# A change to a kernel

A Trainium2 kernel in Tile. Each change is traced through the code before it is run; then its result is given, and at the end why.

## The inputs

From the reference program:

~~~python
D_MODEL = 2048
BATCH = 1
SEQ = 256
DEPTH = 1
DEC_BATCH = 8
DEC_SEQ = 1
PAST_LEN = 256
PAGE_SIZE = 128
W_A = 2048
N_A_GROUPS = 8
A_GROUP = W_A // N_A_GROUPS
CHUNK = 128
W_B = 2048
N_B_BLOCKS = 16
B_BLOCK = W_B // N_B_BLOCKS
CONV_W = 4
C_RG = 8.0
N_HEADS = 16
HEAD_DIM = 128
N_KV = 4
N_IDX_HEADS = 16
IDX_DIM = 64
TOPK_MAX = 256
QBLOCK = 128
N_BRANCH = 3
EPS = 1e-6
SPLIT_SIZES = (W_A, W_A, W_A, W_B, W_B, N_HEADS * HEAD_DIM, N_KV * HEAD_DIM, N_KV * HEAD_DIM, N_IDX_HEADS * IDX_DIM, IDX_DIM, N_IDX_HEADS, N_HEADS * HEAD_DIM, N_BRANCH * D_MODEL)
N_IN = sum(SPLIT_SIZES)
kernel_name = 'hybrid_gmlp_rglru_dsa_decode_step'
_drawn_inputs = setup_inputs
def setup_inputs(seed: int = 0) -> dict:
    kit = iter(jax.random.split(jax.random.key(seed), 40))
    f32 = jnp.float32
    def nrm(shape, s=1.0):
        return jax.random.normal(next(kit), shape, f32) * s
    n_pages = PAST_LEN // PAGE_SIZE
    n_phys = (DEC_BATCH * n_pages * 5) // 4
    a_c = jax.random.uniform(next(kit), (DEPTH, W_B), f32, 0.9, 0.999)
    p = a_c ** (1.0 / C_RG)
    perm = jax.random.permutation(next(kit), n_phys)
    return {
        'x_prompt': nrm((BATCH, SEQ, D_MODEL)),
        'x_sample': nrm((DEC_BATCH, DEC_SEQ, D_MODEL)),
        'c_prompt': nrm((BATCH, D_MODEL)),
        'c_sample': nrm((DEC_BATCH, D_MODEL)),
        'cache_k': nrm((DEPTH, n_phys, PAGE_SIZE, N_KV, HEAD_DIM)),
        'cache_v': nrm((DEPTH, n_phys, PAGE_SIZE, N_KV, HEAD_DIM)),
        'cache_kidx': nrm((DEPTH, n_phys, PAGE_SIZE, IDX_DIM)),
        'state_conv': nrm((DEPTH, DEC_BATCH, CONV_W - 1, W_B)),
        'state_h': nrm((DEPTH, DEC_BATCH, W_B), 0.5),
        'page_table': perm[:DEC_BATCH * n_pages].reshape(DEC_BATCH, n_pages).astype(jnp.int32),
        'w_mod': nrm((DEPTH, D_MODEL, 3 * D_MODEL), 0.5 * D_MODEL ** -0.5),
        'b_mod': nrm((DEPTH, 3 * D_MODEL), 0.01),
        'g_pre': 1.0 + nrm((DEPTH, D_MODEL), 0.02),
        'w_in': nrm((DEPTH, D_MODEL, N_IN), D_MODEL ** -0.5),
        'g_v': 1.0 + nrm((DEPTH, W_A), 0.02),
        'w_s': nrm((DEPTH, N_A_GROUPS, CHUNK, CHUNK), CHUNK ** -0.5),
        'b_s': nrm((DEPTH, N_A_GROUPS, CHUNK), 0.01),
        'w_conv': nrm((DEPTH, CONV_W, W_B), CONV_W ** -0.5),
        'b_conv': nrm((DEPTH, W_B), 0.01),
        'w_rg_a': nrm((DEPTH, N_B_BLOCKS, B_BLOCK, B_BLOCK), B_BLOCK ** -0.5),
        'b_rg_a': nrm((DEPTH, W_B), 0.01),
        'w_rg_x': nrm((DEPTH, N_B_BLOCKS, B_BLOCK, B_BLOCK), B_BLOCK ** -0.5),
        'b_rg_x': nrm((DEPTH, W_B), 0.01),
        'lam': jnp.log(p) - jnp.log1p(-p),
        'w_pa': nrm((DEPTH, W_A, D_MODEL), W_A ** -0.5),
        'w_pb': nrm((DEPTH, W_B, D_MODEL), W_B ** -0.5),
        'w_pc': nrm((DEPTH, N_HEADS * HEAD_DIM, D_MODEL), (N_HEADS * HEAD_DIM) ** -0.5),
        'w_out': nrm((DEPTH, D_MODEL, D_MODEL), D_MODEL ** -0.5),
        'g_post': 1.0 + nrm((DEPTH, D_MODEL), 0.02),
    }
def setup_inputs(seed=0):
    import zlib
    import numpy as np
    out = dict(_drawn_inputs(seed))
    spreads = {}
    factors = {'g_pre': 2.709,
     'g_v': 7.583,
     'b_s': 8.0,
     'b_rg_a': 37.181,
     'b_rg_x': 26.454,
     'g_post': 23.345,
     'b_conv': 3.097}
    for name, (base, spread) in spreads.items():
        noise = np.random.default_rng([zlib.crc32(name.encode()), seed]).standard_normal(out[name].shape)
        drawn = base * np.exp(spread * noise) if base else spread * noise
        out[name] = jnp.asarray(drawn.astype(out[name].dtype))
    for name, factor in factors.items():
        out[name] = (out[name] * factor).astype(out[name].dtype)
    return out
~~~

## The kernel

This version passes the check below. Parts that the changes do not touch are left out, as marked.

~~~python
from collections import defaultdict
from contextlib import ExitStack
import concourse.bass as bass
import concourse.tile as tile
from concourse import mybir
from concourse._compat import with_exitstack
F32 = mybir.dt.float32
F32R = mybir.dt.float32r
I32 = mybir.dt.int32
AF = mybir.ActivationFunctionType
OP = mybir.AluOpType
PSUM = bass.MemoryType.PSUM
P = 128
D = 2048
KB = D // P
NP = 256
NS = 8
T = NP + NS
PAGES = 2
N_PHYS = 20
KEYS = 257
EPS = 1e-6
FILL = -3.0e38
TAKEN = -3.4e38
MASKED = -1.0e30
TOPK = 64
SCALE = 128.0 ** -0.5
U, VA, ZA, XB, ZB, Q, K, V, QI, KI, WI, ZC, GM = (
    0, 2048, 4096, 6144, 8192, 10240, 12288, 12800, 13312, 14336, 14400, 14416, 16464)
ORDER = [("ki", 0)]
ORDER += [("k", j) for j in range(4)] + [("v", j) for j in range(4)] + [("qi", j) for j in range(8)]
ORDER += [("va", j) for j in range(KB)] + [("q", j) for j in range(KB)] + [("zc", j) for j in range(KB)]
ORDER += [x for j in range(KB) for x in (("g2", j), ("pc", j))]
ORDER += [x for j in range(KB) for x in (("u", j), ("za", j))]
ORDER += [x for j in range(KB) for x in (("g0", j), ("pa", j))]
ORDER += [x for j in range(KB) for x in (("xb", j), ("zb", j), ("g1", j - 1)) if x[1] >= 0]
ORDER += [("g1", KB - 1)] + [("pb", j) for j in range(KB)] + [("out", j) for j in range(KB)]
EARLY = 32
PIECES = [(0, 1), (1, 1), (2, 2), (4, 4), (8, 4), (12, 4)]
FOLLOW = [[(0, 0, 1), (8, 0, 1), (16, 0, 1)],
          [(0, 1, 1), (24, 0, 2), (8, 1, 1), (28, 0, 2), (16, 1, 1)]]
FOLLOW += [[(j, k0, nk) for j in range(0, EARLY, 8 // nk)] for k0, nk in PIECES[2:]]
GATES = [(0, 8), (8, 8)]
NRAW = 6
AHEAD = 2
NEAR = 60
CUT = 2
MOD_BY = 22
BATCH = [1, 2, 2, 4, 4, 4, 4, 4]
def _mods():
    out, off = [], 0
    for width in [256 * nk for _, nk in PIECES] + [128 * nk for _, nk in GATES]:
        per = max(1, 1024 // width)
        out.append([])
        for k in range(0, KB, per):
            out[-1].append((width, list(range(k, k + per)), off))
            off += width * per * P
    return out
MODS = _mods()
def _stream():
    items, n = [("m", 0, i) for i in range(len(MODS[0]))], 0
    for q, units in enumerate(FOLLOW):
        ms = [("m", q + 1, i) for i in range(len(MODS[q + 1]))] if q + 1 < len(PIECES) else []
        done = 0
        for x, (j, k0, nk) in enumerate(units):
            while done < len(ms) and (x == 2 if q == 0 else done * MOD_BY * len(units) <= x * EARLY * len(ms)):
                items.append(ms[done])
                done += 1
            items.append(("w", n, [(t, k0, nk) for t in range(j, j + 8 // nk)]))
            n += 1
        assert done == len(ms)
    gate = [("m", q, i) for q in range(len(PIECES), len(MODS)) for i in range(len(MODS[q]))]
    units = 0
    for j in range(EARLY, len(ORDER)):
        for k0 in (0, 8):
            items.append(("w", n, [(j, k0, 8)]))
            n += 1
            if gate and ORDER[j][0] in ("u", "za", "g0", "pa"):
                if units % 16 in (2, 4, 6, 8):
                    items.append(gate.pop(0))
                units += 1
    assert not gate
    return items
STREAM = _stream()
C_GPRE, C_GV, C_GPOST, C_BMOD, C_BCONV, C_WCONV, C_BA, C_BX, C_LAM, C_SH, C_SC, C_END = (
    0, 16, 32, 48, 96, 112, 176, 192, 208, 224, 352, 736)
class Tasks:
    def __init__(self):
        self.at = defaultdict(list)
        self.now = 0
    def spawn(self, gen, delay=1):
        self.at[self.now + delay].append(gen)
    def run(self):
        for gen in self.at.pop(self.now, []):
            d = next(gen, None)
            if d is not None:
                self.at[self.now + d].append(gen)
        self.now += 1
    def drain(self):
        while self.at:
            self.run()
@with_exitstack
def trunk_kernel(ctx: ExitStack, tc: tile.TileContext, a: dict, o: dict):
    nc = tc.nc
    act, dve, pool, pe, sp = nc.scalar, nc.vector, nc.gpsimd, nc.tensor, nc.sync
    const = ctx.enter_context(tc.tile_pool(name="const", bufs=1))
    big = ctx.enter_context(tc.tile_pool(name="big", bufs=6))
    wpool = ctx.enter_context(tc.tile_pool(name="wpool", bufs=1))
    work = ctx.enter_context(tc.tile_pool(name="work", bufs=1))
    ps = ctx.enter_context(tc.tile_pool(name="ps", bufs=1, space=PSUM))
    phase = ExitStack()
    ctx.enter_context(tc.manual_schedule())
    def slot(name, dt=F32, shape=(P, KB, T)):
        return big.tile(list(shape), dt, name=name, tag="big")
    def w(name, n=T, dt=F32):
        return work.tile([P, n], dt, name=name, tag="w", bufs=12)
    def acc(name):
        return ps.tile([P, 512], F32, name=name, tag="acc", bufs=3)
    def pss(name):
        return ps.tile([P, 512], F32, name=name, tag="s", bufs=3)
    def pst(name):
        return ps.tile([P, 512], F32, name=name, tag="t", bufs=2)
    copy = lambda out, x, scale=1.0: act.activation(out, x, AF.Copy, scale=scale)
    mul = lambda out, x, y: dve.tensor_tensor(out, x, y, OP.mult)
    add = lambda out, x, y: dve.tensor_tensor(out, x, y, OP.add)
# ... lines 126 to 128 left out
    ct = const.tile([P, KB, 9], F32, name="ct")
    sp.dma_start(ct.rearrange("p k r -> p (k r)"), a["cT"])
    par = const.tile([P, C_END], F32, name="par")
    cpad = const.tile([P, KB, 32], F32, name="cpad")
    pool.memset(cpad, 0.0)
    ones = const.tile([P, P], F32, name="ones")
    dve.memset(ones, 1.0)
    warm = pst("warm")
    for _ in range(40):
        pe.matmul(warm[:, 0:P], ones, ones, start=True, stop=True)
    jp = w("jp", P, I32)
    pool.iota(jp, pattern=[[1, P]], base=0, channel_multiplier=-1)
    ident = const.tile([P, P], F32, name="ident")
    dve.tensor_scalar(ident, jp, 0.0, None, op0=OP.is_equal)
    def prm(c, k, n=1):
        return par[:, c + k:c + k + n]
    mA = const.tile([P, KB, 9], F32, name="mA")
    mB = const.tile([P, KB, 9], F32, name="mB")
    mG = const.tile([P, KB, 9], F32, name="mG")
    bsc1 = const.tile([P, KB], F32, name="bsc1")
    hb = const.tile([P, 2 * KB], F32, name="hb")
    sqacc = const.tile([P, T], F32, name="sqacc")
    vsr = const.tile([P, KB, NS], F32, name="vsr")
    rowc = const.tile([P, 16], F32, name="rowc")
    xs = const.tile([P, KB, NS], F32, name="xs")
# ... lines 154 to 160 left out
    cp = phase.enter_context(tc.tile_pool(name="attn", bufs=1))
    def ctile(name, shape, dt=F32, bufs=1):
        return cp.tile(list(shape), dt, name=name, tag=name, bufs=bufs)
# ... lines 164 to 170 left out
    rep = ctile("rep", [16, NS, 16])
    dve.tensor_copy(rep, ident[0:16, None, 0:16].to_broadcast([16, NS, 16]))
    blk = ctile("blk", [P, NS])
    dve.memset(blk, 1.0)
# ... lines 175 to 182 left out
    items = STREAM
    m0 = len(MODS[0])
    RAW = {}
    S = {}
    rawx = slot("rawx", shape=(P, 4, 8 * P))
    free = {"w": [wpool.tile([P, 8 * P], F32, name=f"raw{n}") for n in range(NRAW)],
            "m": [wpool.tile([P, 8 * P], F32, name=f"rawm{n}") for n in range(4)]}
    extra = [rawx[:, n, :] for n in range(4)]
    free["m"] += extra
    lent = max(i for i, it in enumerate(items) if it[0] == "m" and it[1] < len(PIECES))
    ahead = {x: [i for i, it in enumerate(items) if it[0] == x] for x in "wm"}
    resting, units = [], [0]
    def next_load(now):
        while resting and resting[0][0] < now:
            r = resting.pop(0)[1]
            if ahead["m"] and (ahead["m"][0] <= lent or not any(r is x for x in extra)):
                free["m"].append(r)
        if ahead["m"] and ahead["m"][0] > lent:
            free["m"] = [x for x in free["m"] if not any(x is y for y in extra)]
        return min((ahead[x][0] for x in "wm" if ahead[x] and free[x]), default=None)
    def load(i):
        it = items[i]
        ahead[it[0]].pop(0)
        r = RAW[i] = free[it[0]].pop(0)
        if it[0] == "m":
            width, ks, off = MODS[it[1]][it[2]]
            n = width * len(ks)
            sp.dma_start(r[:, :n], bass.AP(tensor=a["wmod"].tensor, offset=off, ap=[[n, P], [1, n]]))
        else:
            sp.dma_start(r, a["wall"][it[1]])
    def used(i):
        r = RAW.pop(i)
        if items[i][0] == "m":
            resting.append((units[0], r))
        else:
            free["w"].append(r)
        return r
    NEAR = 60
    SPLIT = {}
    n_split = [0]
    todo = []
    def split_plan(n=AHEAD):
        if ahead["w"] and ahead["w"][0] <= NEAR:
            n = min(n, 1)
        while len(SPLIT) <= n:
            i = n_split[0]
            if i < len(items) and items[i][0] == "m":
                n_split[0] += 1
                continue
            if i not in RAW:
                return
            n_split[0] += 1
            wh = wpool.tile([P, 8 * P], F32R, name="wh", tag="wh", bufs=AHEAD + 1)
            wl = wpool.tile([P, 8 * P], F32R, name="wl", tag="wl", bufs=AHEAD + 1)
            SPLIT[i] = (wh, wl)
            m = 8 * P // CUT
            todo.extend((i, wh, wl, slice(c, c + m)) for c in range(0, 8 * P, m))
    def split_high(n=0):
        i, wh, _, c = todo[n]
        copy(wh[:, c], RAW[i][:, c])
    def split_low():
        i, wh, wl, c = todo.pop(0)
        sub(wl[:, c], RAW[i][:, c], f32(wh[:, c]))
        if c.stop == 8 * P:
            used(i)
    def split_some(n=None):
        for _ in range(len(todo) if n is None else min(n, len(todo))):
            split_high()
            split_low()
    def rstd(out, x, more=None):
        n = out.shape[1]
        v, t = w("nv")[:, 0:n], w("nt")[:, 0:n]
        dve.tensor_scalar(v, x, 1.0 / D, EPS, op0=OP.mult, op1=OP.add)
        if more is not None:
            stt(v, more, 1.0 / D, v, OP.mult, OP.add)
        act.activation(out, v, AF.Sqrt)
        dve.reciprocal(out, out)
        mul(t, out, out)
        stt(t, t, -0.5, v, OP.mult, OP.mult)
        stt(out, t, 1.5, out, OP.add, OP.mult)
    def rstd_rows(sums):
        p = pss("rsP")
        for c, lo in enumerate((0, P, T - P)):
            for i, x in enumerate(sums):
                pe.matmul(p[:, c:c + 1], x[:, lo:lo + P], ones[:, 0:1], start=i == 0, stop=i == len(sums) - 1,
                          skip_group_check=True)
        r, dg = w("rr")[:, 0:3], w("dg")
        rstd(r, p[:, 0:3])
        dve.tensor_scalar(dg[:, 0:P], ident, r[:, 0:1], None, op0=OP.mult)
        dve.tensor_scalar(dg[:, P:NP], ident, r[:, 1:2], None, op0=OP.mult)
        dve.tensor_scalar(dg[:, NP:T], ident[:, P - NS:P], r[:, 2:3], None, op0=OP.mult)
        yield
        p = pss("rbP")
        pe.matmul(p[:, 0:T], ones, dg, start=True, stop=True)
        yield p[:, 0:T]
    xr = slot("xr")
    for i in range(4):
        sp.dma_start(xr[:, 4 * i:4 * i + 4, :], a["xT"][:, 4 * i:4 * i + 4, :])
    while (i := next_load(0)) is not None:
        load(i)
        if i == 1:
            sp.dma_start(par[:, 0:C_SH], a["par"][:, 0:C_SH])
    sp.dma_start(par[:, C_SH:C_END], a["par"][:, C_SH:C_END])
    sp.dma_start(pti, bass.AP(tensor=a["pt"].tensor, offset=0, ap=[[0, P], [1, 16]]))
    act.activation(w("warm")[:, 0:1], ones[:, 0:1], AF.Sqrt)
    sums = [sqacc, w("sqacc2")]
    for k in range(KB):
        s = w("xsq")
        act.activation(sums[k] if k < 2 else s, xr[:, k, :], AF.Square)
        if k > 1:
            add(sums[k % 2], sums[k % 2], s)
    def norm_x():
        add(sqacc, sums[0], sums[1])
        rows = rstd_rows([sqacc])
        next(rows)
        yield
        S["r"] = next(rows)
        yield
        copy(sqacc, S["r"])
        S["r"] = sqacc
    norm = norm_x()
    pool.tensor_copy(xs, xr[:, :, NP:T])
    dve.tensor_scalar(bsc1, prm(C_BMOD, KB, KB), 1.0, None, op0=OP.add)
    dve.tensor_scalar(hb, prm(C_BA, 0, 2 * KB), 0.5, None, op0=OP.mult)
    hh = slot("hh", F32R)
    hl = slot("hl", F32R)
    part = [slot("part0"), slot("part1")]
    tasks = Tasks()
    MOD = {}
    held = []
    done_h = set()
    def groups_of(q):
        width = MODS[q][0][0]
        groups = min(4, width // P)
        return groups, width // groups
    def mod_products(q, m, r):
        width, ks, _ = MODS[q][m]
        groups, n = groups_of(q)
        if m == 0:
            MOD[q] = pst("pmod")
        for x, k in enumerate(ks):
            for g in range(groups):
                c = x * width + g * n
                pe.matmul(MOD[q][32 * g:32 * g + 32, 0:n], cpad[:, k, :], r[:, c:c + n],
                          start=k == 0, stop=k == KB - 1, skip_group_check=True)
    def mod_item(i):
        _, q, m = items[i]
        held.append(i)
        if len(held) < BATCH[q]:
            return
        for x in held:
            mod_products(q, items[x][2], used(x))
        held.clear()
        if m == len(MODS[q]) - 1:
            if q == 0:
                piece = mod_piece(q)
                next(piece)
                next(norm)
                split_plan(0)
                split_high(0)
                for _ in piece:
                    pass
                for n in range(1, CUT):
                    split_high(n)
                for n in range(CUT):
                    split_low()
                next(norm, None)
            elif q < len(PIECES):
                tasks.spawn(mod_piece(q), 0)
                if q == len(PIECES) - 1:
                    tasks.spawn(gather_kix(), 0)
            else:
                tasks.spawn(mod_gate(q - len(PIECES)), 1)
    def mod_turn(q, ms):
        groups, n = groups_of(q)
        r = 32 * groups
        pt = pss("modT")
        for b in range(n // P):
            pe.transpose(pt[:, b * P:b * P + r], ms[0:r, b * P:(b + 1) * P], ident[0:r, 0:r])
        return pt[:, 0:n].rearrange("p (b g r) -> p b g r", b=n // P, g=4)
    def mod_rows(q):
        groups, n = groups_of(q)
        ms = w("ms")
        copy(ms[0:32 * groups, 0:n], MOD.pop(q)[0:32 * groups, 0:n])
        return ms
    def by_k(x, g):
        return x.rearrange("p (g b) r -> p b g r", g=g)
    def by_k1(x, g):
        b = x.shape[1] // g
        return x.rearrange("p (g b) -> p b g", g=g)[:, :, :, None].to_broadcast([P, b, g, 9])
    def mod_piece(q):
        k0, nk = PIECES[q]
        ms = mod_rows(q)
        yield 1
        pt = mod_turn(q, ms)
        ks = slice(k0, k0 + nk)
        g = groups_of(q)[0] // 2
        add(by_k(mB[:, ks, :], g), pt[:, :, 0:g, 0:9], by_k1(prm(C_BMOD, k0, nk), g))
        add(by_k(mA[:, ks, :], g), pt[:, :, g:2 * g, 0:9], by_k1(bsc1[:, ks], g))
        mul(mA[:, ks, :], mA[:, ks, :], prm(C_GPRE, k0, nk)[:, :, None].to_broadcast([P, nk, 9]))
        r = S["r"]
        ts, samples = {}, w("hsm")[:, 0:nk * NS].rearrange("p (k b) -> p k b", k=nk)
        for k in range(k0, k0 + nk + 1):
            if k < k0 + nk:
                t = ts[k] = w("h_")
                stt(t[:, 0:NP], xr[:, k, 0:NP], mA[:, k, 0:1], r[:, 0:NP], OP.mult, OP.mult)
                act.activation(hh[:, k, 0:NP], t[:, 0:NP], AF.Identity, bias=mB[:, k, 0:1])
                if k == k0:
                    mul(samples, xr[:, ks, NP:T], mA[:, ks, 1:9])
                    mul(samples, samples, r[:, None, NP:T].to_broadcast([P, nk, NS]))
                    add(samples, samples, mB[:, ks, 1:9])
                    copy(hh[:, ks, NP:T], samples)
            if k > k0:
                stt(hl[:, k - 1, 0:NP], ts[k - 1][:, 0:NP], mB[:, k - 1, 0:1], f32(hh[:, k - 1, 0:NP]), OP.add,
                    OP.subtract)
                if k == k0 + 1:
                    sub(hl[:, ks, NP:T], samples, f32(hh[:, ks, NP:T]))
                done_h.add(k - 1)
            yield 1
    def mod_gate(q):
        k0, nk = GATES[q]
        ms = mod_rows(len(PIECES) + q)
        yield 1
        pt = mod_turn(len(PIECES) + q, ms)
        ks = slice(k0, k0 + nk)
        add(by_k(mG[:, ks, :], 4), pt[:, :, :, 0:9], by_k1(prm(C_BMOD, 2 * KB + k0, nk), 4))
        mul(mG[:, ks, :], mG[:, ks, :], prm(C_GPOST, k0, nk)[:, :, None].to_broadcast([P, nk, 9]))
    def gather_kix():
        S["pages"] = nc.values_load_multi_w_load_instructions(
            pti[0:1, :], engines=[mybir.EngineType.SP], min_val=0, max_val=N_PHYS - 1,
            skip_runtime_bounds_check_because="a page table holds pages of the caches")[1]
        kix = S["kix"] = slot("kix", shape=(P, NS, KEYS))
        for i in range(NS * PAGES):
            b, g = divmod(i, PAGES)
            sp.dma_start(kix[:, b, g * P:(g + 1) * P], a["cidx"][bass.ds(S["pages"][i] * P, P), :])
            yield 1
    kT = ctile("kT", [P, 4, T])
# ... lines 420 to 431 left out
    def at(name, n=384, bufs=4):
        return cp.tile([P, n], F32, name=name, tag="at", bufs=bufs)
    def post_ki(j, src):
        copy(wiT, src[0:16])
        copy(kiT[64:P, :], src[64:P])
        sp.dma_start(kiT[0:64, :], kiT[64:P, :])
        act.dma_start(o["ki"], kiT[64:P, :])
# ... lines 439 to 441 left out
        for c in range(2):
            pe.transpose(p[:, c * 16:c * 16 + 16], wiT[:, c * P:(c + 1) * P], ident[0:16, 0:16])
        pe.matmul(p[:, 32:32 + NS], rep.rearrange("p b h -> p (b h)"), wiT[:, NP:T], start=True, stop=True,
                  skip_group_check=True)
        dve.tensor_scalar(wn.rearrange("p c h -> p (c h)"), p[:, 0:32], 1.0 / 32, None, op0=OP.mult)
        stt(wsel, p[:, 32:32 + NS], 1.0 / 32, blk, OP.mult, OP.mult)
        yield 2
        copy(kih, kiT[:, 0:NP])
        sub(kil, kiT[:, 0:NP], f32(kih))
        pool.tensor_copy(S["kix"][0:64, :, 256], kiT[0:64, NP:T])
    def post_k(j, src):
        copy(kT[:, j, :], src)
        if j == 3:
            act.dma_start(o["k"], kT)
        return
        yield
    def post_v(j, src):
        vt = w("vt")
        copy(vt, src)
        act.dma_start(o["v"][j], vt)
        yield 1
        p = pst("vP")
        for c in range(2):
            pe.transpose(p[:, c * P:(c + 1) * P], vt[:, c * P:(c + 1) * P], ident)
        pe.transpose(p[0:NS, 256:384], vt[:, NP:T], ident)
        dve.tensor_copy(vn[:, :, j * P:(j + 1) * P], p[:, 0:256].rearrange("p (c d) -> p c d", c=2))
        dve.tensor_copy(vs8[:, j * P:(j + 1) * P], p[0:NS, 256:384])
        if j == 3:
            yield 2
            p = pst("vsP")
            pe.matmul(p, sel.rearrange("b c r -> b (c r)"), vs8, start=True, stop=True)
            copy(vsb, p)
    def post_qi(j, src):
        qs = src[:, NP:T].rearrange("p (c s) -> p c s", c=4)
# ... lines 476 to 480 left out
        for e in range(2):
            h, g = slice(64 * e, 64 * e + 64), slice(64 - 64 * e, P - 64 * e)
            copy(qq[e][h], src[h, 0:NP])
            pool.tensor_tensor(qq[e][g], src[h, 0:NP], f32(qq[e][h]), OP.subtract)
        yield 2
        lg = [pss("lgP") for _ in range(2)]
        for e in range(2):
            for lo, hi in ((0, P), (P, NP)):
                for x in (kih, kil):
                    pe.matmul(lg[e][:, lo:lo + hi], qq[e][:, lo:hi], x[:, 0:hi], start=x is kih, stop=x is kil,
                              skip_group_check=True)
        for e in range(2):
            r = at("relu")
            act.activation(r, lg[e][:, 0:384], AF.Relu)
            hd = 2 * j + e
            for c, (lo, hi) in enumerate(((0, P), (P, 384))):
                if hd == 0:
                    dve.tensor_scalar(score[:, lo:hi], r[:, lo:hi], wn[:, c, 0:1], None, op0=OP.mult)
                else:
                    stt(score[:, lo:hi], r[:, lo:hi], wn[:, c, hd:hd + 1], score[:, lo:hi], OP.mult, OP.add)
        if j == 7:
            tasks.spawn(top_k(), 1)
    def causal(x, fill):
        pool.affine_select(x[:, 0:P], x[:, 0:P], [[-1, P]], OP.is_ge, fill, base=0, channel_multiplier=1)
        pool.affine_select(x[:, P:384], x[:, P:384], [[-1, NP]], OP.is_ge, fill, base=P, channel_multiplier=1)
    def top_k():
        causal(score, FILL)
        p = pss("slP")
        for s in range(2):
            for c in range(4):
                b = 2 * c + s
                pe.matmul(p[32 * c:32 * c + 32, 0:KEYS], qipad[:, c, 32 * s:32 * s + 32], S["kix"][:, b, :],
                          start=s == 0, stop=s == 1, skip_group_check=True)
        sr = at("srelu")
        act.activation(sr[:, 0:KEYS], p[:, 0:KEYS], AF.Relu)
        yield 1
        p = pst("ssP")
        pe.matmul(p[0:NS, 0:KEYS], wsel, sr[:, 0:KEYS], start=True, stop=True)
        copy(ss, p[0:NS, 0:KEYS])
        mx = [ctile(f"mx{i}", [P, 8]) for i in range(3)]
        for r in range(TOPK // 8):
# ... lines 522 to 526 left out
        causal(bias, MASKED)
        S["gkv"] = [slot(f"gkv{i}", shape=(P, NS, 2, 2, P)) for i in range(2)]
        tasks.spawn(gather(0), 1)
        yield 1
# ... lines 531 to 538 left out
        p = pst("brP")
        pe.matmul(p[:, 0:KEYS], sel.rearrange("b c r -> b (c r)"), ss, start=True, stop=True)
        copy(biasr, p[:, 0:KEYS])
    def post_va(j, src):
        if j == 0:
            S["vA"] = slot("vA", shape=(P, 2, D))
        g = w("ga")
        act.activation(g, src, AF.Gelu_apprx_tanh)
        s = w("gsq")
        act.activation(s, g, AF.Square)
        if j == 0:
            pool.tensor_copy(sqacc, s)
        else:
            pool.tensor_tensor(sqacc, sqacc, s, OP.add)
        pool.tensor_copy(vsr[:, j, :], g[:, NP:T])
        yield 2
        p = pst("vaP")
        for c in range(2):
            pe.transpose(p[:, c * P:(c + 1) * P], g[:, c * P:(c + 1) * P], ident)
        copy(S["vA"][:, :, j * P:(j + 1) * P], p[:, 0:256].rearrange("p (c d) -> p c d", c=2))
        if j == KB - 1:
            yield 56
            p = pst("vnP")
            for c in range(2):
                pe.matmul(p[:, c:c + 1], sqacc[:, c * P:(c + 1) * P], ones[:, 0:1], start=True, stop=True,
                          skip_group_check=True)
            pe.matmul(p[:, 2:2 + NS], ones, sqacc[:, NP:T], start=True, stop=True, skip_group_check=True)
            r = const.tile([P, 10], F32, name="vrs")
            rstd(r, p[:, 0:10])
# ... lines 568 to 574 left out
    def post_q(h, src):
# ... lines 576 to 578 left out
        qt = w("qt")
        copy(qt, src)
        qs = qt[:, NP:T].rearrange("p (c s) -> p c s", c=4)
        for s in range(2):
            dve.tensor_copy(qpad[n % 2][:, :, 36 * s + hh4], qs[:, :, s])
        if hh4 == 3:
            tasks.spawn(sample(n), 8 if n == 2 else 3)
        yield 1
        p = pss("sP")
        pe.matmul(p[:, 0:P], qt[:, 0:P], kT[:, n, 0:P], start=True, stop=True, skip_group_check=True)
        pe.matmul(p[:, P:384], qt[:, P:NP], kT[:, n, 0:NP], start=True, stop=True, skip_group_check=True)
# ... lines 590 to 618 left out
    def gather(pair):
        for i in range(NS * PAGES):
            half, page = divmod(i, NS)
            sp.dma_start(S["gkv"][half][:, page].rearrange("p w n x -> p (w n x)"),
                         a["ckv"][pair, bass.ds(S["pages"][i] * P, P), :])
            if i % 2:
                yield 1
# ... lines 626 to 671 left out
    def hi_lo(j, x, scale=1.0, pair=None):
        ah, al = pair or (S["ah"], S["al"])
        copy(ah[:, j, :], x, scale)
        if scale == 1.0:
            sub(al[:, j, :], x, f32(ah[:, j, :]))
        else:
            stt(al[:, j, :], x, scale, f32(ah[:, j, :]), OP.mult, OP.subtract)
    def operands(j):
        if j == 0:
            S["ah"] = slot("ah", F32R)
            S["al"] = slot("al", F32R)
    def silu2(src):
        t = w("tz")
        act.activation(t, src, AF.Tanh, scale=0.5)
        d = w("dz")
        stt(d, t, 1.0, src, OP.add, OP.mult)
        return d
    def post_zc(j, src):
        d = silu2(src)
        if j < 8:
            yield 8 - j
        operands(j)
        x = w("xc_")
        stt(x, S["oc"][:, j, :], 0.5, d, OP.mult, OP.mult)
        hi_lo(j, x)
    G = {}
    def post_g(j, src):
        t = G[j] = w("tg")
        act.activation(t, src, AF.Tanh, scale=0.5)
        return
        yield
    def post_pc(j, src):
        if j == 0:
            S["mg"] = slot("mg")
        stt(S["mg"][:, j, :], G.pop(j), 1.0, src, OP.add, OP.mult)
        return
        yield
    def post_pa(j, src):
        x = w("gp")
        stt(x, G.pop(j), 1.0, src, OP.add, OP.mult)
        pool.tensor_tensor(S["mg"][:, j, :], S["mg"][:, j, :], x, OP.add)
        return
        yield
    def post_g1(j, src):
        act.activation(S["tg"][:, j, :], src, AF.Tanh, scale=0.5)
        return
        yield
    def post_pb(j, src):
        if j == 0:
            S["mh"] = slot("mh", F32R)
            S["ml"] = slot("ml", F32R)
        x = w("gp")
        stt(x, S["tg"][:, j, :], 1.0, src, OP.add, OP.mult)
        add(x, x, S["mg"][:, j, :])
        hi_lo(j, x, 0.5, (S["mh"], S["ml"]))
        return
        yield
    def post_u(j, src):
# ... lines 730 to 732 left out
        act.activation(gu, src, AF.Gelu_apprx_tanh)
        p = pss("spP")
        for c in range(2):
            pe.matmul(p[:, c * P:(c + 1) * P], S["vA"][:, c, j * P:(j + 1) * P], S["wsT"][:, g, :], start=True,
                      stop=True, skip_group_check=True)
        yield 1
        x = w("sp")
# ... lines 740 to 744 left out
    def post_za(j, src):
        d = silu2(src)
        x = G.pop(j)
        stt(x, x, 0.5, d, OP.mult, OP.mult)
        hi_lo(j, x)
        return
        yield
    def post_xb(j, src):
        operands(j)
        xp = S["xp"][j % 3]
        copy(xp[:, 3:3 + T], src)
        xc = w("xc")
        taps = [prm(C_WCONV, i * KB + j) for i in range(4)]
# ... lines 758 to 764 left out
        wgh, wgl, xch, xcl = S["gate"]
        copy(wgh, S["wrg"][:, :, j, :])
        pool.tensor_tensor(wgl, S["wrg"][:, :, j, :], f32(wgh), OP.subtract)
        copy(xch, xc)
        pool.tensor_tensor(xcl, xc, f32(xch), OP.subtract)
        yield 1
        p = [pss("gaP"), pss("giP")]
        for i in range(2):
            for n, (x, y) in enumerate(((wgh, xch), (wgh, xcl), (wgl, xch))):
# ... lines 774 to 795 left out
        x = w("hx")
        stt(x, h, 0.5, G.pop(j), OP.mult, OP.mult)
        hi_lo(j, x)
        if j == KB - 1:
            sp.dma_start(o["conv"], S["convo"])
            sp.dma_start(o["h"], S["hout"])
    def post_zb(j, src):
        G[j] = silu2(src)
        return
        yield
    def post_out(j, src):
        if j == 0:
            S["o"] = slot("o")
            S["x"] = slot("x", shape=(P, 2, D))
            sp.dma_start(S["x"], a["xp"].rearrange("(c p) d -> p c d", c=2))
            act.activation(w("warm")[:, 0:1], ones[:, 0:1], AF.Sqrt)
        s = sqacc if j == 0 else w("osq")
        act.activation(s, src, AF.Square)
        if 0 < j < KB - 1:
# ... lines 815 to 820 left out
    POST = dict(ki=post_ki, k=post_k, v=post_v, qi=post_qi, va=post_va, q=post_q, zc=post_zc, g2=post_g, pc=post_pc,
                u=post_u, za=post_za, g0=post_g, pa=post_pa, xb=post_xb, zb=post_zb, g1=post_g1, pb=post_pb,
                out=post_out)
    def start_a():
        phase.close()
        ab = phase.enter_context(tc.tile_pool(name="branches", bufs=1))
        S["wsT"] = ab.tile([P, 8, P], F32, name="wsT")
        S["bsb"] = ab.tile([P, 8, P], F32, name="bsb")
# ... lines 829 to 833 left out
        S["tg"] = ab.tile([P, KB, T], F32, name="tg")
        S["xp"] = [ab.tile([P, 3 + T], F32, name=f"xp{i}") for i in range(3)]
        for x in S["xp"]:
            pool.memset(x[:, 0:3], 0.0)
        S["gate"] = [ab.tile([P, 2, P], F32R, name=f"wg{i}") for i in range(2)]
        S["gate"] += [ab.tile([P, T], F32R, name=f"xcs{i}") for i in range(2)]
        S["convo"] = ab.tile([P, KB, 27], F32, name="convo")
        S["hout"] = ab.tile([P, KB, 9], F32, name="hout")
        S["cl"] = ab.tile([P, KB], F32, name="cl")
        log_sigmoid(ab, S["cl"], prm(C_LAM, 0, KB))
        pool.tensor_copy(S["convo"][:, :, 3:19].rearrange("p k (j b) -> p k j b", j=2), st[:, :, 1:3, :])
        cs = S["cs"] = ab.tile([P, KB, NS], F32, name="cs")
        ct_ = ab.tile([P, KB, NS], F32, name="ct_")
        for i in range(3):
            x = ct_ if i else cs
            taps = prm(C_WCONV, i * KB, KB)[:, :, None].to_broadcast([P, KB, NS])
            pool.tensor_tensor(x, st[:, :, i, :], taps, OP.mult)
            y = x if i else prm(C_BCONV, 0, KB)[:, :, None].to_broadcast([P, KB, NS])
            pool.tensor_tensor(cs, cs, y, OP.add)
    def log_sigmoid(ab, out, x):
        t = [ab.tile([P, KB], F32, name=f"ls{i}") for i in range(4)]
        dve.tensor_scalar(t[0], x, -1.0, None, op0=OP.mult)
        dve.tensor_tensor(t[0], t[0], x, OP.min)
        act.activation(t[0], t[0], AF.Exp)
        dve.tensor_scalar(t[1], t[0], 2.0, None, op0=OP.add)
        dve.reciprocal(t[1], t[1])
        mul(t[0], t[0], t[1])
        mul(t[1], t[0], t[0])
        last = 19
        dve.tensor_scalar(t[2], t[1], 1.0 / last, 1.0 / (last - 2), op0=OP.mult, op1=OP.add)
        for d in range(last - 4, 0, -2):
            mul(t[2], t[2], t[1])
            dve.tensor_scalar(t[2], t[2], 1.0 / d, None, op0=OP.add)
        mul(t[2], t[2], t[0])
        dve.tensor_scalar(t[3], x, 0.0, 4.0, op0=OP.min, op1=OP.mult)
        stt(out, t[2], -8.0, t[3], OP.mult, OP.add)
    def start_b():
        S["wrg"] = slot("wrg", shape=(P, 2, KB, P))
        sp.dma_start(S["wrg"], a["wrg"])
    BEFORE = {("pc", 8): start_a, ("pa", 2): start_b}
    RHS = dict(pc="a", pa="a", pb="a", out="m")
    ACC = {}
    def product(j, k0, nk, wh, wl):
        kind, f = ORDER[j]
        if k0 == 0 and (kind, f) in BEFORE:
            BEFORE[kind, f]()
        early = j < EARLY
        last = k0 + nk == KB
        if early or k0 == 0:
            ACC[j] = pss("acc") if early and not last and j % 4 == 3 else acc("acc")
        c = ACC[j]
        xh, xl = {None: (hh, hl), "a": (S.get("ah"), S.get("al")), "m": (S.get("mh"), S.get("ml"))}[RHS.get(kind)]
        assert RHS.get(kind) or done_h.issuperset(range(k0, k0 + nk))
        for kk in range(nk):
            k = k0 + kk
            for n, (x, y) in enumerate(((wh, xh), (wh, xl), (wl, xh))):
                pe.matmul(c[:, 0:T], x[:, kk * P:(kk + 1) * P], y[:, k, :],
                          start=n == 0 and (kk == 0 if early else k == 0),
                          stop=n == 2 and (kk == nk - 1 if early else k == KB - 1))
        if early:
            pj = part[j // KB][:, j % KB, :]
            if k0 == 0:
                (copy if j % 2 else dve.tensor_copy)(pj, c[:, 0:T])
            elif not last:
                add(pj, c[:, 0:T], pj)
            else:
                x = w("sum")
                add(x, c[:, 0:T], pj)
                tasks.spawn(POST[kind](f, x), 1)
        elif last:
            tasks.spawn(POST[kind](f, c[:, 0:T]), 1)
        tasks.run()
    for i, it in enumerate(items):
        while (x := next_load(units[0])) is not None:
            load(x)
        if i == 1:
            next(norm)
        late = it[0] == 'w' and ORDER[it[2][0][0]][0] == "zb"
        pieces = len(it[2]) if it[0] == "w" else 0
        if i >= m0 and not late:
            split_plan()
            split_some(CUT // 2 if pieces > 2 else None)
        if it[0] == "m":
            mod_item(i)
            continue
        units[0] += 1
        wh, wl = SPLIT.pop(i)
        col = 0
        for j, k0, nk in it[2]:
            product(j, k0, nk, wh[:, col:col + nk * P], wl[:, col:col + nk * P])
            col += nk * P
            if col == 4 * P:
                split_some()
        if late:
            split_plan(AHEAD - 1)
            split_some()
    tasks.drain()
    banks = {}
    def turn(c, g):
        p = banks[c, g] = (acc if len(banks) < 3 else pss if len(banks) < 5 else pst)("oT")
        for i in range(4):
            pe.transpose(p[:, i * P:(i + 1) * P], S["o"][:, 4 * g + i, c * P:(c + 1) * P], ident)
    def sums_of(p, x):
        for c in range(2):
            pe.matmul(p[:, c:c + 1], x[:, c * P:(c + 1) * P], ones[:, 0:1], start=True, stop=True,
                      skip_group_check=True)
        pe.matmul(p[:, 2:10], ones, x[:, NP:T], start=True, stop=True, skip_group_check=True)
    p = pss("rsP")
    r = w("rr")[:, 0:10]
    turn(0, 0)
# ... lines 944 to 947 left out
    for c, g in order[1:]:
        turn(c, g)
    yt = slot("yt", shape=(P, 2, 512))
    for c, g in order:
        if (c, g) == (0, 3):
# ... lines 953 to 957 left out
        if (c, g) in ((1, 0), (1, 2)):
            t = yt[:, g // 2, :]
            act.activation(t, banks[c, g], AF.Copy, scale=r[:, c:c + 1])
            pool.tensor_tensor(y, y, t, OP.add)
        else:
            stt(y, banks[c, g], r[:, c:c + 1], y, OP.mult, OP.add)
        sp.dma_start(o["yp"][c * P:(c + 1) * P, g * 512:(g + 1) * 512], y)
    phase.close()
def _layout(i):
# ... lines 967 to 971 left out
    tiles = {}
    for n, (kind, j) in enumerate(ORDER):
        if kind == "ki":
# ... lines 975 to 977 left out
            t[:, :, 64:P] = v[:, :, KI:KI + 64]
        else:
            m, c = (i[mats[kind]][0], j * P) if kind in mats else (w_in, cols[kind] + j * P)
            t = m[:, c:c + P].reshape(KB, P, P)
        tiles[n] = t
    for kind, n, blocks in STREAM:
        if kind == "w":
            at = 0
            for j, k0, nk in blocks:
                wall[n, :, at:at + nk] = tiles[j][k0:k0 + nk].transpose(1, 0, 2)
                at += nk
    wm = i["w_mod"][0].reshape(KB, P, 3, D)
    cols_of = [np.concatenate([wm[:, :, t, k0 * P:(k0 + nk) * P] for t in (0, 1)], 2) for k0, nk in PIECES]
    cols_of += [wm[:, :, 2, k0 * P:(k0 + nk) * P] for k0, nk in GATES]
    wmod = np.concatenate([np.concatenate([v[k] for k in ks], 1).reshape(-1)
                           for v, loads in zip(cols_of, MODS) for _, ks, _ in loads])[None]
    def feat(x):
        return np.moveaxis(x.reshape(x.shape[:-1] + (KB, P)), -1, 0)
    x = np.concatenate([i["x_prompt"][0], i["x_sample"][:, 0]], 0)
    c = np.concatenate([i["c_prompt"], i["c_sample"]], 0)
# ... lines 998 to 1002 left out
    ins = dict(
        wall=wall.reshape(-1, P, 8 * P), wmod=wmod, par=par,
        xp=i["x_prompt"][0], xT=feat(x).transpose(0, 2, 1), cT=feat(c).transpose(0, 2, 1).reshape(P, -1),
        pt=i["page_table"].reshape(1, -1),
        ckv=np.stack([i["cache_k"][0].transpose(0, 3, 2, 1), i["cache_v"][0]], 2).reshape(
            -1, P, 2, 2, 2 * P).transpose(3, 0, 1, 2, 4).reshape(2, -1, 4 * P),
# ... lines 1009 to 1013 left out
OUTS = dict(yp=(NP, D), ys=(P, KB, NS), k=(P, 4, T), v=(4, P, T), ki=(64, T), conv=(P, KB, 27), h=(P, KB, 9), gv=(P, KB, NS))
def _build(nc, ins):
    a = {n: nc.dram_tensor(f"in_{n}", v.shape, mybir.dt.from_np(v.dtype), kind="ExternalInput").ap()
         for n, v in ins.items()}
    o = {n: nc.dram_tensor(f"out_{n}", s, F32, kind="ExternalOutput").ap() for n, s in OUTS.items()}
    with tile.TileContext(nc) as tc:
        trunk_kernel(tc, a, o)
def _results(r):
    import numpy as np
    yp, ys, k, v, ki, conv, h, gv = (np.asarray(r[f"out_{n}"]) for n in OUTS)
    def rows(x):
        return np.ascontiguousarray(x.transpose(2, 1, 0).reshape(x.shape[2], -1))
    kt = k.transpose(2, 1, 0)
    vt = v.transpose(2, 0, 1)
    kit = ki.T
    cv = conv.transpose(2, 1, 0).reshape(27, D)
    hr = rows(h)
    c = np.ascontiguousarray
    return (c(yp[None]), c(rows(ys)[:, None]), c(kt[None, None, :NP]), c(vt[None, None, :NP]), c(kit[None, None, :NP]),
            c(cv[None, None, 0:3]), c(hr[None, 0:1]), c(kt[None, NP:, None]), c(vt[None, NP:, None]),
            c(kit[None, NP:, None]), c(cv[3:].reshape(1, 3, NS, D).transpose(0, 2, 1, 3)), c(hr[None, 1:]),
            c(rows(gv)[None, :, None]))
def kernel(**inputs):
    import numpy as np
    import concourse.bacc as bacc
    from concourse.bass_utils import run_bass_kernel_spmd
    ins = _layout({n: np.asarray(v) for n, v in inputs.items()})
    nc = bacc.Bacc("TRN2", target_bir_lowering=False, num_devices=1, dynamic_dma_scratch_size=1024)
    _build(nc, ins)
    r = run_bass_kernel_spmd(nc, [{f"in_{n}": v for n, v in ins.items()}], core_ids=[0])
    return _results(r.results[0])
~~~

## The check

Each version is built for the chip and then run in the instruction-level simulator with its race detector on. The run must end, and the outputs must be finite and agree with the reference within bounds. A version can fail by a data race, a semaphore race, a deadlock, NaN or inf, wrong values, a read of memory that it has not written, or a refusal by the build. The simulator fills memory that was never written with NaN and refuses most reads of bytes that still belong to an earlier tile. Tile gives a tile its slot at its first write; tiles of one tag take their slots in the order in which the code first writes them, while other ready work may be reordered; a deadlock over slots is found when the kernel is built.

## Change 1, to the kernel above

~~~diff
--- before.py
+++ after.py
@@ -38,14 +38,14 @@
 EARLY = 32
 PIECES = [(0, 1), (1, 1), (2, 2), (4, 4), (8, 4), (12, 4)]
 FOLLOW = [[(0, 0, 1), (8, 0, 1), (16, 0, 1)],
-          [(0, 1, 1), (24, 0, 2), (8, 1, 1), (28, 0, 2), (16, 1, 1)]]
+          [(0, 1, 1), (8, 1, 1), (24, 0, 2), (16, 1, 1), (28, 0, 2)]]
 FOLLOW += [[(j, k0, nk) for j in range(0, EARLY, 8 // nk)] for k0, nk in PIECES[2:]]
 GATES = [(0, 8), (8, 8)]
+VISITS = [(2, 2), (0, 1, 3, 4), (0, 1, 3, 5), (0, 3, 6, 9), (0, 3, 6, 9)]
 NRAW = 6
 AHEAD = 2
 NEAR = 60
 CUT = 2
-MOD_BY = 22
 BATCH = [1, 2, 2, 4, 4, 4, 4, 4]
 def _mods():
     out, off = [], 0
@@ -63,7 +63,7 @@
         ms = [("m", q + 1, i) for i in range(len(MODS[q + 1]))] if q + 1 < len(PIECES) else []
         done = 0
         for x, (j, k0, nk) in enumerate(units):
-            while done < len(ms) and (x == 2 if q == 0 else done * MOD_BY * len(units) <= x * EARLY * len(ms)):
+            while done < len(ms) and x >= VISITS[q][done // BATCH[q + 1]]:
                 items.append(ms[done])
                 done += 1
             items.append(("w", n, [(t, k0, nk) for t in range(j, j + 8 // nk)]))
@@ -280,7 +280,7 @@
         sp.dma_start(xr[:, 4 * i:4 * i + 4, :], a["xT"][:, 4 * i:4 * i + 4, :])
     while (i := next_load(0)) is not None:
         load(i)
-        if i == 1:
+        if i == m0 - 1:
             sp.dma_start(par[:, 0:C_SH], a["par"][:, 0:C_SH])
     sp.dma_start(par[:, C_SH:C_END], a["par"][:, C_SH:C_END])
     sp.dma_start(pti, bass.AP(tensor=a["pt"].tensor, offset=0, ap=[[0, P], [1, 16]]))
@@ -301,6 +301,7 @@
         copy(sqacc, S["r"])
         S["r"] = sqacc
     norm = norm_x()
+    next(norm)
     pool.tensor_copy(xs, xr[:, :, NP:T])
     dve.tensor_scalar(bsc1, prm(C_BMOD, KB, KB), 1.0, None, op0=OP.add)
     dve.tensor_scalar(hb, prm(C_BA, 0, 2 * KB), 0.5, None, op0=OP.mult)
@@ -311,17 +312,15 @@
     MOD = {}
     held = []
     done_h = set()
-    def groups_of(q):
-        width = MODS[q][0][0]
-        groups = min(4, width // P)
-        return groups, width // groups
+    def group_of(q):
+        return MODS[q][0][0] // 4
     def mod_products(q, m, r):
         width, ks, _ = MODS[q][m]
-        groups, n = groups_of(q)
+        n = group_of(q)
         if m == 0:
             MOD[q] = pst("pmod")
         for x, k in enumerate(ks):
-            for g in range(groups):
+            for g in range(4):
                 c = x * width + g * n
                 pe.matmul(MOD[q][32 * g:32 * g + 32, 0:n], cpad[:, k, :], r[:, c:c + n],
                           start=k == 0, stop=k == KB - 1, skip_group_check=True)
@@ -354,16 +353,21 @@
             else:
                 tasks.spawn(mod_gate(q - len(PIECES)), 1)
     def mod_turn(q, ms):
-        groups, n = groups_of(q)
-        r = 32 * groups
+        n = group_of(q)
         pt = pss("modT")
+        if n < P:
+            rows = ident.rearrange("p (a g r) -> p g a r", a=2, g=2)
+            for g in range(2):
+                pe.matmul(pt[n * g:n * g + n, 0:64], ms[:, 0:n], rows[:, g], start=True, stop=True,
+                          skip_group_check=True)
+            return pt[:, 0:64].rearrange("p (b g r) -> p b g r", b=1, g=2)
         for b in range(n // P):
-            pe.transpose(pt[:, b * P:b * P + r], ms[0:r, b * P:(b + 1) * P], ident[0:r, 0:r])
+            pe.transpose(pt[:, b * P:b * P + P], ms[:, b * P:(b + 1) * P], ident)
         return pt[:, 0:n].rearrange("p (b g r) -> p b g r", b=n // P, g=4)
     def mod_rows(q):
-        groups, n = groups_of(q)
+        n = group_of(q)
         ms = w("ms")
-        copy(ms[0:32 * groups, 0:n], MOD.pop(q)[0:32 * groups, 0:n])
+        copy(ms[:, 0:n], MOD.pop(q)[:, 0:n])
         return ms
     def by_k(x, g):
         return x.rearrange("p (g b) r -> p b g r", g=g)
@@ -376,7 +380,7 @@
         yield 1
         pt = mod_turn(q, ms)
         ks = slice(k0, k0 + nk)
-        g = groups_of(q)[0] // 2
+        g = pt.shape[2] // 2
         add(by_k(mB[:, ks, :], g), pt[:, :, 0:g, 0:9], by_k1(prm(C_BMOD, k0, nk), g))
         add(by_k(mA[:, ks, :], g), pt[:, :, g:2 * g, 0:9], by_k1(bsc1[:, ks], g))
         mul(mA[:, ks, :], mA[:, ks, :], prm(C_GPRE, k0, nk)[:, :, None].to_broadcast([P, nk, 9]))
@@ -392,6 +396,8 @@
                     mul(samples, samples, r[:, None, NP:T].to_broadcast([P, nk, NS]))
                     add(samples, samples, mB[:, ks, 1:9])
                     copy(hh[:, ks, NP:T], samples)
+            if nk == 4 and q == 3 and k > k0:
+                yield 1
             if k > k0:
                 stt(hl[:, k - 1, 0:NP], ts[k - 1][:, 0:NP], mB[:, k - 1, 0:1], f32(hh[:, k - 1, 0:NP]), OP.add,
                     OP.subtract)
@@ -880,7 +886,7 @@
         early = j < EARLY
         last = k0 + nk == KB
         if early or k0 == 0:
-            ACC[j] = pss("acc") if early and not last and j % 4 == 3 else acc("acc")
+            ACC[j] = pss("acc") if early and not last and j % 2 else acc("acc")
         c = ACC[j]
         xh, xl = {None: (hh, hl), "a": (S.get("ah"), S.get("al")), "m": (S.get("mh"), S.get("ml"))}[RHS.get(kind)]
         assert RHS.get(kind) or done_h.issuperset(range(k0, k0 + nk))
@@ -893,7 +899,7 @@
         if early:
             pj = part[j // KB][:, j % KB, :]
             if k0 == 0:
-                (copy if j % 2 else dve.tensor_copy)(pj, c[:, 0:T])
+                (copy if j % 2 or nk > 1 else dve.tensor_copy)(pj, c[:, 0:T])
             elif not last:
                 add(pj, c[:, 0:T], pj)
             else:
@@ -906,8 +912,6 @@
     for i, it in enumerate(items):
         while (x := next_load(units[0])) is not None:
             load(x)
-        if i == 1:
-            next(norm)
         late = it[0] == 'w' and ORDER[it[2][0][0]][0] == "zb"
         pieces = len(it[2]) if it[0] == "w" else 0
         if i >= m0 and not late:
~~~

### Trace

1. Hunks in order.
- `FOLLOW[1]` is reordered, `VISITS` is added and `MOD_BY` is dropped. This changes the order of `STREAM`.
- The `_stream` condition places "m" items by `VISITS[q][done // BATCH[q + 1]]`.
- The `par[:, 0:C_SH]` DMA moves from `i == 1` to `i == m0 - 1`.
- The first `next(norm)` moves ahead of the main loop (tags "w", "s").
- `group_of` always makes four groups, n = width // 4, in the `pmod` bank (tag "t").
- `mod_turn` gets a branch for n < 128: two matmuls into `modT` (tag "s") with a strided `ident` view.
- `mod_rows` copies 128 partitions by n columns.
- `g = pt.shape[2] // 2`.
- An extra `yield 1` is added for q == 3.
- Early accumulators go to `pss` for odd j.
- The first evacuation goes to ScalarE when nk > 1.
- `next(norm)` at `i == 1` is removed.

2. Stream indices. Widths are 256, 256, 512, 1024 ×3, and per is 4, 4, 2, 1, so the item counts are 4, 4, 8, 16, 16, 16 and m0 = 4.
- q=0: 4 items, BATCH 2, indices 0..1 of (2, 2), all at x=2 as before.
- q=1: 8 items, BATCH 2, indices 0..3, at x = 0, 1, 3, 4, with 5 units.
- q=2: 16 items, BATCH 4, at x = 0, 1, 3, 5, with 8 units.
- q=3 and q=4: at x = 0, 3, 6, 9, with 16 units.
- q=5: `ms` is empty, so `VISITS[5]` is never indexed.
`assert done == len(ms)` holds each time. `_layout` fills `wall` from `STREAM`, so the host layout follows the new order.

3. Does `assert RHS.get(kind) or done_h.issuperset(...)` hold? Each `product` ends in one `tasks.run()`. `mod_piece` run 0 does `mod_rows`, and run r handles k = k0+r-1.
- Piece 1 is spawned before unit (16,0,1). Its 8 products cover the 3 runs needed before (0,1,1). The new order places (24,0,2) later, and it needs only k=0,1.
- Piece 2 is spawned before (28,0,2), which has 4 products. Run 0 does rows, run 1 k=2, run 2 k=3 (adds 2), run 3 k=4 (adds 3). The next product needs {2,3}, which is exactly met.
- Piece 3 is spawned at x=5 of 8 units, leaving 12 products. It needs 1+1+4×2 = 10 runs with the extra yields.
- Pieces 4 and 5 are spawned at x=9, leaving 14 products for 6 runs.
All are done in time.

4. Are buffers loaded before use?
- `free["m"]` holds 8 buffers and the first loop loads "m" items 0–3 and 6–9, so i == 3 occurs. The `par` DMA is therefore traced before `bsc1` and `hb` read it.
- A buffer returns when `resting[0][0] < now`. Items 0–3 rest at unit 0 and return after one unit, then take q=1's first four. Items 6–9 rest at unit 2 and return after (16,0,1), then take q=1's last four.
- Later batches hold at most 4 and have at least one unit between them. The batch at x=0 follows the previous batch by at least one unit, and the other four buffers have already prefetched it.
`RAW.pop` finds its key.

5. The moved `next(norm)` runs `add(sqacc, sums[0], sums[1])`, three matmuls into `rsP`, `rstd` and the `dg` writes. Both sums are written by the loop just above, and `ident` and `ones` earlier. The second `next(norm)` in `mod_item` still sets `S["r"]` before the piece body reads it. Between `dg` and its reader only `ms` takes a "w" slot, so 12 buffers are ample.

6. `mod_products` with n=64, trip x=0, k=0: c = 0, 64, 128, 192.
- By `cols_of` these are shift features 0–63, shift 64–127, scale 0–63 and scale 64–127. They land in quadrants 0–3, columns 0:64.
- The last trip, x=3, g=3, has c = 960 and ends at 1024, in bounds.
- Each group starts in its own quadrant. The Trainium skill's "PSUM — Partial Sum Buffer" states that a first matmul clears bits only over the quadrants it writes, so the groups are independent.
- All 128 partitions by 64 columns are written before `copy(ms[:, 0:n], ...)`, and `cpad` is zero-padded.

7. The new turn. Column index of `ident` = a·64 + g·32 + r. `rows[:, g]` has shape [128, 2, 32] and selects columns g·32+r and 64+g·32+r.
- out[m, (a,r)] = ms[a·64+g·32+r, m].
- g=0 gives quadrant 0 (shift low) for a=0 and quadrant 2 (scale low) for a=1, written to partitions 0–63.
- g=1 gives quadrant 1 (shift high) and quadrant 3 (scale high), written to partitions 64–127.
So `pt[p, 0, 0, r]` is the shift of feature p and `pt[p, 0, 1, r]` is the scale. With g = 1, `mB` takes `0:1` and `mA` takes `1:2`, shapes [128,1,1,9]. For wider pieces `pt.shape[2]` is 4 and g = 2, the old value.

8. Legality and banks for these matmuls.
- Both operands start at SBUF partition 0 with K=128, M=64 and 64 moving elements. The later steps (64, 1) stay inside the 128-element row.
- The outputs start at partitions 0 and 64. "TensorE: Matmul & The Clock Gate" allows column positions 0/32/64/96, taken from the output's start partition.
- These are two column tiles of one row tile on disjoint quadrants, which may share a bank. Both carry `start=True, stop=True` and `skip_group_check=True`.
- The operands are fp32 and the selector is 0/1, the same form as `pe.matmul(p[:, 0:T], ones, dg, ...)`. The finite `ms` keeps the products finite.
- The reads `0:9` and `32:41` lie in written columns.

9. Tag "s" pressure (bufs=3) from `j % 2`. Each early accumulator opens with `start` at kk == 0 and is read in the same `product` call, so it is short-lived.
- `modT` is written in run 1 and read by the two `add` lines of that same step.
- `rbP` is copied to `sqacc` before any product.
- When `last` holds, the accumulator stays on `acc`, so the post functions' `pss` tiles are not affected.
Every reader of an "s" tile is traced before the third following allocation, so no cycle over slots forms.

10. Tag "w" under the extra yield.
- Products during piece 3 are neither last nor posting (k0=2, nk=2), so they allocate no "w" tile.
- The piece holds `ms`, `hsm` and four `h_` tiles, six of 12.
- The yield sits between the ScalarE write of `hh[:, k]` and the `stt` for `hl[:, k-1]`. Tile orders the `stt` by data after the write of `hh[:, k-1]` that it reads, and `done_h.add` still follows the `hl` write.

11. Evacuation engine. For (24,0,2) and (28,0,2), `copy` on ScalarE reads PSUM and writes fp32 `part[1][:, j % 16]`, which is legal. Later `add(pj, c, pj)` has a single PSUM input. Each j still meets k0 == 0 first: (0,1,1), (8,1,1) and (16,1,1) follow `FOLLOW[0]`, and j=24–31 start at k0=0. While the modulation pieces run, tag "t" has only `warm` and one `pmod` live at a time. Lines 126–128 and 154–160 are left out and are not changed.

12. No fault was found. Space is unchanged. The tightest schedule point is piece 2, done on the fourth of four runs. The riskiest new access is the strided `rows[:, g]` matmul into `pt[n * g:n * g + n, 0:64]`, closed by the index mapping of step 7 and by the two writes covering all 128 partitions. A builder refusal of that operand is the remaining risk. The forecast is a pass.

Verdict before the run: it passes the check (chance of passing: 80 in 100).

### Result

The version passed the check. It also gave the right result on a Trainium2 chip.

## Why change 1 passed

A near version failed with a data race:

~~~text
PsumBankConflict: PSUM bank conflict (core 0): PE WRITE(modT_353) and the earlier PE WRITE(modT_353) both use PSUM bank 3, partitions 0-31, and nothing orders them: the earlier instruction is PE instruction #109 and engine PE is only synchronized with PE instructions through #107. PSUM collision: two Tensor Engine matmuls from different row tiles (stationary operands at SBUF partitions 0 and 64, tiling mode 32x64) write the same PSUM bank quadrant (partitions 0-63 and 0-63) without ordering. The PE array runs different row tiles of one tiling mode concurrently; on trn2 this is NRT error 1004 (PSUM_COLLISION) at 4 or more fp32 columns per matmul and silently wrong sums at 1-2 columns.
[cut]
~~~

From that version to this one:

~~~diff
--- before.py
+++ after.py
@@ -357,7 +357,7 @@
         pt = pss("modT")
         if n < P:
-            for g in range(4):
-                f, r = slice(n * (g % 2), n * (g % 2) + n), slice(32 * g, 32 * g + 32)
-                pe.matmul(pt[f, 32 * (g // 2):32 * (g // 2) + 32], ms[r, 0:n], ident[r, r], start=True, stop=True,
+            rows = ident.rearrange("p (a g r) -> p g a r", a=2, g=2)
+            for g in range(2):
+                pe.matmul(pt[n * g:n * g + n, 0:64], ms[:, 0:n], rows[:, g], start=True, stop=True,
                           skip_group_check=True)
             return pt[:, 0:64].rearrange("p (b g r) -> p b g r", b=1, g=2)
~~~

The most fragile place is the `n < P` branch of `mod_turn`, where several matmuls write one `modT` bank. The rule is stated both in the message and in the Trainium skill's "PSUM — Partial Sum Buffer": matmuls from different row tiles of one tiling mode must not write one bank quadrant unordered. The page, not the message, adds that column tiles on disjoint partitions may share a bank.

The near version used `ms[r, 0:n]` with `r = slice(32 * g, 32 * g + 32)`, which makes four row tiles of K=32, M=64, the message's 32x64 mode. With `f` set by `g % 2`, g=0 and g=2 have stationary operands at partitions 0 and 64 and both write partitions 0-63, the pair the message describes. Their columns, 0:32 and 32:64, are disjoint, which does not help within one bank quadrant. By the code, g=1 and g=3 meet the same way on partitions 64-127, which the printed message does not report. At 32 columns per matmul the message implies error 1004 on a chip (not run).

The passing line uses `ms[:, 0:n]`, all 128 partitions from 0, so both matmuls belong to one row tile. The selection of rows moves into the moving operand `rows[:, g]`. The outputs `pt[n * g:n * g + n, 0:64]` cover partitions 0-63 and 64-127, so no quadrant is written twice.

The trace in hindsight. Step 8 decided it: both operands start at partition 0 with K=128, giving two column tiles of one row tile on disjoint quadrants. Step 7 supplied the index mapping. The result settles the doubt in step 12: the builder accepts the strided `rows[:, g]` operand, and the chip run gave right values with it. It also confirms that piece 2 meets the `done_h` assert in its four runs. Step 6 rested in part on left-out lines, since the write of the conditioning values into `cpad` is not printed.

To carry over. When a change puts several small matmuls into one PSUM tile, list each one's stationary start partition and output partitions. Two from different row tiles of one tiling mode that write the same quadrant collide even on disjoint columns, unless something orders them.
